# A change to a kernel

A Trainium2 kernel in raw Bass. Each change is traced through the code before it is run; then its result is given, and at the end why.

## The inputs

From the reference program:

~~~python
D_MODEL = 1024
BATCH = 1
SEQ = 256
DEPTH = 1
HEAD_DIM = 64
MOBA_HEADS = 8
MOBA_BLOCK = 256
MOBA_TOPK = 3
MOBA_Q_CHUNK = 16
SWA_Q_HEADS = 8
SWA_KV_HEADS = 2
SWA_WINDOW = 128
MEM_LEN = 256
XATTN_HEADS = 4
XATTN_HEAD_DIM = 128
N_GROUPS = 4
EXPERTS_PER_GROUP = 8
EXPERT_TOPK = 2
D_EXPERT = 256
RMS_EPS = 1e-6
NEG = -1e30
MOBA_WIDTH = MOBA_HEADS * HEAD_DIM
SWA_Q_WIDTH = SWA_Q_HEADS * HEAD_DIM
SWA_KV_WIDTH = SWA_KV_HEADS * HEAD_DIM
IN_SPLITS = (MOBA_WIDTH, MOBA_WIDTH, MOBA_WIDTH,
             SWA_Q_WIDTH, SWA_KV_WIDTH, SWA_KV_WIDTH,
             D_MODEL, D_MODEL)
IN_WIDTH = sum(IN_SPLITS)
kernel_name = "hybrid_moba_swa_gated_hiermoe"
_drawn_inputs = setup_inputs
def setup_inputs(seed: int = 0) -> dict:
    key = jax.random.key(seed)
    ks = jax.random.split(key, 24)
    L, D = DEPTH, D_MODEL
    f32 = jnp.float32
    nrm = lambda k, shape, fan_in: jax.random.normal(k, shape, f32) * (fan_in ** -0.5)
    gain = lambda k, shape: 1.0 + 0.02 * jax.random.normal(k, shape, f32)
    return {
        "x": jax.random.normal(ks[0], (BATCH, SEQ, D), f32),
        "mem": jax.random.normal(ks[1], (BATCH, MEM_LEN, D), f32),
        "mix_norm_g": gain(ks[2], (L, D)),
        "w_in": nrm(ks[3], (L, D, IN_WIDTH), D),
        "moba_out_w": nrm(ks[4], (L, MOBA_WIDTH, D), MOBA_WIDTH),
        "swa_out_w": nrm(ks[5], (L, SWA_Q_WIDTH, D), SWA_Q_WIDTH),
        "swa_sinks": 0.5 * jax.random.normal(ks[6], (L, SWA_Q_HEADS), f32),
        "mix_out_w": nrm(ks[7], (L, D, D), D),
        "xattn_norm_g": gain(ks[8], (L, D)),
        "mem_norm_g": gain(ks[9], (L, D)),
        "xattn_wq": nrm(ks[10], (L, D, XATTN_HEADS * XATTN_HEAD_DIM), D),
        "xattn_wkv": nrm(ks[11], (L, D, 2 * XATTN_HEADS * XATTN_HEAD_DIM), D),
        "xattn_wo": nrm(ks[12], (L, XATTN_HEADS * XATTN_HEAD_DIM, D), XATTN_HEADS * XATTN_HEAD_DIM),
        "ffn_norm_g": gain(ks[13], (L, D)),
        "router_group_w": nrm(ks[14], (L, D, N_GROUPS), D),
        "router_group_b": 0.01 * jax.random.normal(ks[15], (L, N_GROUPS), f32),
        "router_expert_w": nrm(ks[16], (L, D, N_GROUPS * EXPERTS_PER_GROUP), D),
        "router_expert_b": 0.01 * jax.random.normal(ks[17], (L, N_GROUPS * EXPERTS_PER_GROUP), f32),
        "expert_w_gate": nrm(ks[18], (L, N_GROUPS, EXPERTS_PER_GROUP, D, D_EXPERT), D),
        "expert_w_up": nrm(ks[19], (L, N_GROUPS, EXPERTS_PER_GROUP, D, D_EXPERT), D),
        "expert_w_down": nrm(ks[20], (L, N_GROUPS, EXPERTS_PER_GROUP, D_EXPERT, D), D_EXPERT),
        "final_norm_g": gain(ks[21], (D,)),
    }
def setup_inputs(seed=0):
    import zlib
    import numpy as np
    out = dict(_drawn_inputs(seed))
    spreads = {}
    factors = {'xattn_norm_g': 8.0,
     'mem_norm_g': 8.0,
     'router_group_b': 200.0,
     'router_expert_b': 42.488,
     'final_norm_g': 20.814,
     'ffn_norm_g': 8.0}
    for name, (base, spread) in spreads.items():
        noise = np.random.default_rng([zlib.crc32(name.encode()), seed]).standard_normal(out[name].shape)
        drawn = base * np.exp(spread * noise) if base else spread * noise
        out[name] = __import__('jax').numpy.asarray(drawn.astype(out[name].dtype))
    for name, factor in factors.items():
        out[name] = (out[name] * factor).astype(out[name].dtype)
    return out
~~~

## The kernel

This version passes the check below. Parts that the changes do not touch are left out, as marked.

~~~python
from contextlib import ExitStack
import concourse.bass as bass
from concourse import mybir
P = 128
class HalvesByK:
    def __init__(self, first, second, each):
        self.parts, self.each = (first, second), each
    def __getitem__(self, index):
        part, k = divmod(index[1], self.each)
        return self.parts[part][(index[0], k, *index[2:])]
def hybrid_layer(nc, x, mem, mix_norm_g, w_in, moba_out_w, swa_out_w, swa_sinks, mix_out_w, xattn_norm_g,
                 mem_norm_g, xattn_wq, xattn_wkv, xattn_wo, ffn_norm_g, router_group_w, router_group_b,
# ... lines 13 to 17 left out
    T, D = x.shape[1], x.shape[2]
    TT, KD = T // P, D // P
# ... lines 20 to 25 left out
    NE, FE = NG * EPG, expert_w_gate.shape[4]
    KF = FE // P
    WIN = 32
    QE = P // WIN
    QUADS = NE // QE
    ROUNDS = T // WIN
    EPS, NEG, BIG = 1e-6, -1e30, -3e38
    UNLISTED = 1000
    CW = 256
# ... lines 35 to 84 left out
    GU_CHUNKS, MOE_CHUNKS = KD, KD + KF * 2
    PAIR_CHUNKS = 2 * MOE_CHUNKS
    ROUND_PAIRS = QUADS // 2
    SLOTS = 24
    LAST_QUAD = 1
    def slot_of_chunk(i):
        return i % SLOTS
# ... lines 92 to 104 left out
    with ctx:
# ... lines 106 to 162 left out
        slots = [slot_pairs[s // 2][:, s % 2 * 2048:(s % 2 + 1) * 2048] for s in range(SLOTS)]
# ... lines 164 to 170 left out
        xg = sb("xg", [P, TT, D], F32, xn_at)
# ... lines 172 to 177 left out
        hidT = sb("hidT", [P, KF, P], F32, own + 2048)
        selwT = sb("selwT", [P, T], F32, own + 4096)
        sel = sb("sel", [P, TT, QE, WIN], F32, own + 5120)
# ... lines 181 to 187 left out
        fin_rows = sb("fin_rows", [P, TT, D], F32, slot_at[0])
        fin_half = sb("fin_half", [P, TT, 512], F32, slot_at[1])
        fin_g = sb("fin_g", [P, D], F32, slot_at[2])
        y1_last = sb("y1_last", [P, 512], F32, slot_at[3])
        g_row = sb("g_row", [1, D], F32, slot_at[4])
        ones_row = sb("ones_row", [1, P], F32, slot_at[5])
# ... lines 194 to 211 left out
        picked, both = small("picked", [P, TT, 2, NE], F32R), small("both", [P, TT, NE], F32R)
# ... lines 213 to 224 left out
        mean_sq = sb("mean_sq", [P, 4 + 1, TT, 2], F32)
        mean_eps, rnorm = (sb(n, [P, 4 + 1, TT], F32) for n in ("mean_eps", "rnorm"))
# ... lines 227 to 239 left out
        PJ, SC, PT, PO = ([ctx.enter_context(nc.psum_tensor(f"{n}{i}", [P, 512], F32)) for i in range(2)]
                          for n in ("proj", "score", "probt", "attno"))
        LOGIT, LISTED, COUNTS = SC[0], SC[1], PT[0]
        ACC = ((PO[0], PJ[1]), (PO[1], PT[1]))
        HID_T, SEL_T = PT[0][:, 0:KF * P], SC[1][:, 0:T]
        LAST_UP = PT[0][:, FE:2 * FE]
        LAST_Y1 = (SC[1][:, 0:CW], PT[0][:, 0:CW])
        NT_BANKS = (PT[0], PT[1], SC[0], SC[1])
        VA_BANKS, VX_BANKS, XT_BANKS = PO, PT, PJ
        MIX_BANKS = (PO, SC)
        MERGE_BANKS = ((PJ, PO), (PT, SC))
        MG_BANKS = (PJ[0], PJ[1], PT[0], SC[0])
        NT_BANKS3 = (SC[0], SC[1], PT[1])
        LAST_NT, LAST_XO = (PO[1], SC[1]), (PT[0], PJ[1])
        LOGITS_T = PJ[0]
        def sem(name):
            return ctx.enter_context(nc.semaphore(name))
        x_in = [sem(f"x_in{t}") for t in range(TT)]
        mem_in, first_gain_in, gain_in, small_in, wr_in, fin_in, gm_in = (
            sem(n) for n in ("mem_in", "first_gain_in", "gain_in", "small_in", "wr_in", "fin_in", "gm_in"))
        w_first_in, hi_part, lo_part = (sem(n) for n in ("w_first_in", "hi_part", "lo_part"))
        w_in_sem = [sem(f"w_loaded{i}") for i in range(NW)]
        moe_in = [sem(f"moe_loaded{i}") for i in range(SLOTS)]
        ends_in = [sem(f"first_and_last_loaded{c}") for c in range(MOE_CHUNKS)]
        LAST_LANDED = 48
        last_cols_in = sem("last_columns_loaded")
        c_ident, c_ones, c_misc, c_gain, c_sink = (
            sem(n) for n in ("c_ident", "c_ones", "c_misc", "c_gain", "c_sink"))
        c_gain_ps = sem("c_gain_ps")
        hi_done, lo_done, half_done, ev_act, ev_dve = (
            sem(n) for n in ("hi_done", "lo_done", "half_done", "ev_act", "ev_dve"))
        sq_done, ms_done, rs_done, xn_done, row_ps, row_set = (
            sem(n) for n in ("sq_done", "ms_done", "rs_done", "xn_done", "row_ps", "row_set"))
        nt_ps, nt_hi, nt_lo = (sem(n) for n in ("nt_ps", "nt_hi", "nt_lo"))
        s_ps, s_bias, s_max, s_exp, s_inv, s_norm, pt_ps, pt_sb, pv_ps, mix_hi, mix_lo = (
            sem(n) for n in ("s_ps", "s_bias", "s_max", "s_exp", "s_inv", "s_norm", "pt_ps", "pt_sb", "pv_ps",
                             "mix_hi", "mix_lo"))
        gate_tile_ps = sem("gate_tile_ps")
        sig_done, mg_part, mg_sum, mg_ps, mg_hi, mg_lo = (
            sem(n) for n in ("sig_done", "mg_part", "mg_sum", "mg_ps", "mg_hi", "mg_lo"))
        xscale_set = sem("xscale_set")
        xs_ps, xs_max, xs_exp, xs_inv, xs_norm, xpt_ps, xpt_act, xpt_dve, xpv_ps, ox_hi, ox_lo = (
            sem(n) for n in ("xs_ps", "xs_max", "xs_exp", "xs_inv", "xs_norm", "xpt_ps", "xpt_act", "xpt_dve",
                             "xpv_ps", "ox_hi", "ox_lo"))
        fin_g_ps, fin_g_set, ones_row_set = (sem(n) for n in ("fin_g_ps", "fin_g_set", "ones_row_set"))
        h3_act, h3_dve, r_ew, r_weight, r_posm, r_slots, w_step, logits_ps = (
            sem(n) for n in ("h3_act", "h3_dve", "r_ew", "r_weight", "r_posm", "r_slots", "w_step", "logits_ps"))
        r_step, r_top, r_exp, r_mask, pos_ps, trips_set = (
            sem(n) for n in ("r_step", "r_top", "r_exp", "r_mask", "pos_ps", "trips_set"))
        sel_made, gather_ps, moe_x_sb, selT_ps, selT_sb, chunk_used, silu_done, hid_done = (
            sem(n) for n in ("sel_made", "gather_ps", "moe_x_sb", "selT_ps", "selT_sb", "chunk_used",
# ... lines 291 to 297 stand in the diff
        slots_moved = sem("slots_moved")
        xg_done, res_copied = sem("xg_done"), sem("res_copied")
        back_ps = [[sem(f"back_ps{t}{half}") for half in range(2)] for t in range(TT)]
        fin_xg, fin_act, fin_dve, out_done = (sem(n) for n in ("fin_xg", "fin_act", "fin_dve", "out_done"))
        block = ctx.enter_context(nc.Block())
        MEM_NORM, X2_NORM, X3_NORM, FINAL_NORM = 1, 2, 3, 4
        V1 = last["vx"]
        def sq_count(n, t):
            return 2 * n + t + 1 if n in (0, MEM_NORM) else 4 + 4 * (n - X2_NORM) + 3 + t
        STEPS = HEADS + 3
        FIRST_UNDER = 6
        XS_BANKS = (SC[0], SC[1], PO[0], PO[1])
# ... lines 310 to 316 left out
        def _(sp):
# ... lines 318 to 324 left out
            def load_whole(i, quad):
                s, c, e0 = slot_of_chunk(i), i % MOE_CHUNKS, quad * QE
                if c < GU_CHUNKS:
                    e, j = divmod(c, 2)
                    src = whole_v[j][:, bass.ds(e0 + e, 1), :]
                else:
                    src = whole_down_v[:, bass.ds(e0 + c - GU_CHUNKS, 1), :]
                sp.dma_start(slots[s][:].unsqueeze(1), src).then_inc(moe_in[s], 16)
            def load_gate_or_up(c, s, e0, arrived):
                kh, j, pair = c // QE, c // 2 % 2, c % 2
                dst = slots[s][:].rearrange("p (e n) -> p e n", e=2)
                for i in range(2):
                    e = e0 + 2 * pair + i
                    sp.dma_start(dst[:, i:i + 1], (wg_v, wu_v)[j][kh, :, e:e + 1, :]).then_inc(arrived, 16)
            def load_down_pair(c, s, e0, arrived):
                kt, pair = divmod(c - GU_CHUNKS, 2)
                dst = slots[s][:].rearrange("p (e d) -> p e d", e=2)
                for i in range(2):
                    e = e0 + 2 * pair + i
                    sp.dma_start(dst[:, i:i + 1], wd_v[kt, :, e:e + 1, :]).then_inc(arrived, 16)
            def load_first(i):
                if i >= MOE_CHUNKS:
                    load_whole(i, 1)
                elif i < GU_CHUNKS:
                    sp.dma_start(slots[i][:].rearrange("p (e n) -> p e n", e=QE), first_v[i % 2][i // 2, :, 0:QE, :])\
                        .then_inc(ends_in[i], 16)
                else:
                    load_down_pair(i, i, 0, ends_in[i])
            def load_last(c):
                s, e0 = slot_of_chunk(LAST_QUAD * MOE_CHUNKS + c), NE - QE
                if c < GU_CHUNKS:
                    load_gate_or_up(c, s, e0, ends_in[c])
                else:
                    half, kt = divmod(c - GU_CHUNKS, KF)
                    parts = 2 if c == MOE_CHUNKS - 1 else 1
                    width = 512 // parts
                    for i in range(parts):
                        col = half * 512 + i * width
                        dst = slots[s][:, i * QE * width:(i + 1) * QE * width].rearrange("p (e d) -> p e d", e=QE)
                        sp.dma_start(dst, wd_v[kt, :, e0:e0 + QE, col:col + width])\
                            .then_inc(last_cols_in if i else ends_in[c], 16)
# ... lines 366 to 424 left out
            more = sp.value_load(trips[0:1, 0:1], min_val=ROUND_PAIRS - 2, max_val=ROUND_PAIRS * ROUNDS - 2)
# ... lines 426 to 429 left out
            for c in range(MOE_CHUNKS):
                sp.wait_ge(chunk_used, more * PAIR_CHUNKS + user_before(3 * MOE_CHUNKS + c))
                load_last(c)
            sp.wait_ge(fin_act, 1)
            for t, half, scaled in ((0, 0, 1), (0, 1, 2), (1, 1, 3)):
                cols = slice(half * 512, (half + 1) * 512)
                sp.wait_ge(fin_dve, scaled)
                sp.dma_start(out[0, t * P:(t + 1) * P, cols], fin_rows[:, t, cols]).then_inc(out_done, 16)
            sp.wait_ge(out_done, 16 * 2 * TT)
        @block.gpsimd
        def _(pool):
# ... lines 441 to 471 left out
            def inverse_root(n):
                for t in range(TT):
                    pool.wait_ge(ms_done, 2 * n + t + 1)
# ... lines 475 to 504 left out
            for t in range(TT):
# ... lines 506 to 510 left out
                pool.tensor_tensor(wboth[:, t], wboth[:, t], wfirst[:, t], ALU.add).then_inc(r_weight, 1)
            inverse_root(FINAL_NORM)
        @block.scalar
        def _(act):
# ... lines 515 to 523 left out
            def squares(n, src, t, half, junk=xn):
                cols = slice(half * 512, (half + 1) * 512)
                act.activation(junk[:, t, cols], src, ACT.Square, scale=float(D) ** -0.5,
                               accum_out=mean_sq[:, n, t, half:half + 1]).then_inc(sq_done, 1)
            def whole_squares(n, rows, t):
                act.activation(xn[:, t], rows[:, t], ACT.Square, scale=float(D) ** -0.5,
                               accum_out=mean_sq[:, n, t, 0:1]).then_inc(sq_done, 1)
            def row_squares(n, rows, t, half):
                act.activation(PO[0][:], rows[:, t, half * 512:(half + 1) * 512], ACT.Square, scale=float(D) ** -0.5,
                               accum_out=mean_sq[:, n, t, half:half + 1]).then_inc(sq_done, 1)
                act.wait_ge(sq_done, 5 + 4 * (n - X2_NORM) + 2 * half + t)
            def unit_hi(n, hi, u):
                act.wait_ge(nt_ps, 4 * n + u + 1)
                for i in range(2):
                    k = 2 * u + i
                    op = act.activation(hi[:, k], NT_BANKS[u][:, i * T:(i + 1) * T], ACT.Copy,
                                        scale=gains[:, n, k:k + 1])
# ... lines 541 to 557 left out
            def evacuate_values():
                act.wait_ge(half_done, 2 * last["va"] + 2)
                for t in range(TT):
                    act.wait_ge(rs_done, t + 1)
                    act.activation(va[:, t], VA_BANKS[t][:], ACT.Copy, scale=rnorm[:, 0, t:t + 1]).then_inc(ev_act, 1)
            def exponentials(j):
                b = j % 2
                act.wait_ge(s_max, s_max_count(j))
                for tt in range(TT):
                    cols = slice(0, P) if tt == 0 else slice(P, SK)
                    for hh in range(2):
                        i = 2 * tt + hh
                        act.activation(scores[:, b, hh, cols], scores[:, b, hh, cols], ACT.Exp,
                                       bias=nmax[:, b, tt, hh:hh + 1], accum_out=rsum[:, b, i:i + 1]).then_inc(s_exp, 1)
# ... lines 572 to 599 left out
            for c in range(FIRST_UNDER):
# ... lines 601 to 607 left out
                if c == 0:
                    act.wait_ge(mem_in, 16)
                    act.wait_ge(sq_done, TT)
# ... lines 611 to 668 left out
            for half in range(2):
                for t in range(TT):
                    row_squares(X2_NORM, xres, t, half)
            step(at["qx"])
            step(last["qx"])
            def xexponentials(h):
                act.wait_ge(xs_max, 2 * h + 2)
                for tt in range(TT):
                    act.activation(xprob[:, h, tt], XS_BANKS[h][:, tt * T:(tt + 1) * T], ACT.Exp,
                                   scale=xscale[:, tt:tt + 1], bias=xnmax[:, h, tt:tt + 1],
                                   accum_out=xsum[:, h, tt:tt + 1]).then_inc(xs_exp, 1)
# ... lines 680 to 699 left out
            def h3_out(u):
                act.wait_ge(nt_ps, 4 * X3_NORM + u + 1)
# ... lines 702 to 705 left out
            for t in range(TT):
                row_squares(X3_NORM, xres, t, 0)
            h3_out(2)
            for t in range(TT):
                act.wait_ge(ev_dve, evac_count(NC - 1) + t)
                row_squares(X3_NORM, xres, t, 1)
            act.wait_ge(logits_t_ps, 1)
            act.activation(logits_t[:], LOGITS_T[:, 0:P], ACT.Copy).then_inc(logits_t_set, 1)
            for t in range(TT):
                act.wait_ge(rs_done, 2 * X3_NORM + t + 1)
                if t:
                    act.wait_ge(logits_ps, 1)
                for h in range(2):
# ... lines 719 to 721 left out
                    act.activation(dst, src, ACT.Copy, scale=rnorm[:, X3_NORM, t:t + 1]).then_inc(xg_done, 1)
            act.wait_ge(r_top, 2)
            for t in range(TT):
                act.activation(g_exp[:, t], g_log[:, t, 0:NG], ACT.Exp, bias=g_neg[:, t:t + 1],
                               accum_out=g_sum[:, t:t + 1]).then_inc(r_exp, 1)
            for t in range(TT):
                act.activation(e2[:, t:t + 1], e_top[:, t, 1:2], ACT.Exp, bias=e_neg[:, t:t + 1]).then_inc(r_exp, 1)
            def expert_quad(n, gate_chunks=GU_CHUNKS):
                act.wait_ge(chunk_used, n * MOE_CHUNKS + gate_chunks)
                act.activation(hid[:], PJ[0][:, 0:FE], ACT.Silu).then_inc(silu_done, 1)
                act.wait_ge(hidT_ps, n + 1)
                act.activation(hidT[:], HID_T.rearrange("p (k s) -> p k s", k=KF), ACT.Copy).then_inc(hidT_sb, 1)
                act.wait_ge(y0_ps, n + 1)
                act.activation(y0_sb[:], SC[0][:], ACT.Copy).then_inc(y_act, 1)
            expert_quad(0)
            act.wait_ge(trips_set, 1)
            more = act.value_load(trips[0:1, 0:1], min_val=ROUND_PAIRS - 2, max_val=ROUND_PAIRS * ROUNDS - 2)
            with act.Fori(0, more + 1) as turn:
                expert_quad(turn * 2 + 1)
                expert_quad(turn * 2 + 2)
# ... lines 742 to 751 stand in the diff
                cols = slice(0, 512 if t else CW)
                act.activation(fin_rows[:, t, cols], fin_half[:, t, cols], ACT.Copy,
                               scale=rnorm[:, FINAL_NORM, t:t + 1]).then_inc(fin_act, 1)
            act.wait_ge(fin_act, TT)
            act.dma_start(out[0, P:T, 0:512], fin_rows[:, 1, 0:512]).then_inc(out_done, 16)
        @block.vector
        def _(dve):
            def means(n, t):
                dve.wait_ge(sq_done, sq_count(n, t))
                dve.tensor_scalar(mean_eps[:, n, t:t + 1], mean_sq[:, n, t, 0:1], mean_sq[:, n, t, 1:2], EPS,
                                  ALU.add, ALU.add).then_inc(ms_done, 1)
            def normalise(n, src, tiles=range(TT)):
                for t in range(TT):
                    means(n, t)
# ... lines 766 to 782 left out
            def bias_and_max(j):
# ... lines 784 to 787 left out
                for hh in range(2):
                    h = 2 * (j % PAIRS) + hh
                    dve.scalar_tensor_tensor(out=scores[:, b, hh], in0=dist[:, int(swa)], scalar=2.0 ** -(h + 1),
                                             in1=SC[hh][:, 0:SK], op0=ALU.mult, op1=ALU.add).then_inc(s_bias, 1)
# ... lines 792 to 796 left out
                if swa:
# ... lines 798 to 803 left out
                    dve.tensor_tensor(sink_arg[:, b].rearrange("p (t h) -> p t h", t=2), nmax[:, b],
                                      sinks[:, h:h + 2].unsqueeze(1).broadcast_to([P, 2, 2]), ALU.add)\
                        .then_inc(s_max, 1)
            sunk = [0]
            def inverse_sums(j):
                b = j % 2
                dve.wait_ge(s_exp, s_exp_count(j))
                if j >= PAIRS:
                    dve.tensor_tensor(rsum[:, b], rsum[:, b], sink_exp[:, b], ALU.add).then_inc(c_sink, 1)
# ... lines 813 to 819 left out
            def evacuate(c):
                k, i, src = kinds[c], kinds[:c].count(kinds[c]), PJ[c % 2]
                if k == "gate":
                    if i % 2:
                        ab, m = divmod(i // 2, 2)
                        dve.wait_ge(rs_done, TT)
                        for t in range(TT):
                            dve.wait_ge(*((half_done, 2 * c + 2) if t else (gate_tile_ps, i // 2 + 1)))
                            dve.tensor_scalar(gates[:, t, ab, m * 512:(m + 1) * 512], PJ[1 - t][:], rnorm[:, 0, t:t + 1],
# ... lines 829 to 833 left out
                if k in ("qa", "qb"):
                    op = dve.scalar_tensor_tensor(out=(qa if k == "qa" else qb)[:, 2 * i:2 * i + 2], in0=two,
                                                  scalar=float(HD) ** -0.5, in1=rows, op0=ALU.mult, op1=ALU.mult)
                elif k == "ka":
                    op = dve.tensor_tensor(ka[:, 2 * i:2 * i + 2], two, rows, ALU.mult)
                else:
                    for g in range(2):
                        for half in range(2):
                            dve.tensor_tensor(kb2[half * HD:(half + 1) * HD, g], src[g * HD:(g + 1) * HD, 0:T],
# ... lines 843 to 861 left out
            for c in range(FIRST_UNDER):
                split_lo(2 * c + 2)
                if c == 0:
                    for t in range(TT):
                        means(0, t)
# ... lines 867 to 929 left out
            def add_residual(src, col):
                dst = xres[:, :, col:col + CW]
                dve.tensor_tensor(dst, dst, src[:].rearrange("p (t n) -> p t n", t=TT), ALU.add).then_inc(ev_dve, 1)
            def add_mixed(banks, col):
                for t in range(TT):
                    dst = xres[:, t, col:col + 512]
                    dve.tensor_tensor(dst, dst, banks[t][:], ALU.add).then_inc(ev_dve, 1)
# ... lines 937 to 999 left out
            for m in range(3):
                c, half = at["xo"] + m // 2, m % 2
                dve.wait_ge(half_done, 2 * c + half + 1)
                add_residual((PT if half else PJ)[c % 2], m * CW)
            dve.wait_ge(nt_ps, 4 * X3_NORM + 2)
            dve.tensor_copy(h3T[1][:], NT_BANKS3[1][:].rearrange("p (k q) -> p k q", k=2)).then_inc(h3_dve, 1)
            def last_h3_out(t):
                tokens = slice(t * P, (t + 1) * P)
                dve.wait_ge(nt_ps, 4 * X3_NORM + 4 + t)
                dve.tensor_copy(h3T[3][:, :, tokens], LAST_NT[t][:].rearrange("p (k q) -> p k q", k=2)[:, :, tokens])\
                    .then_inc(h3_dve, 1)
            for t in range(TT):
# ... lines 1012 to 1015 left out
                dst = xres[:, t, 3 * CW:]
                dve.tensor_tensor(dst, dst, LAST_XO[t][:, 0:CW], ALU.add).then_inc(ev_dve, 1)
            for t in range(TT):
                last_h3_out(t)
                means(X3_NORM, t)
# ... lines 1021 to 1031 left out
            dve.wait_ge(rs_done, 2 * (X3_NORM + 1))
            dve.wait_ge(logits_ps, 1)
            for t in range(TT):
                mark([t], dve.scalar_tensor_tensor(out=g_log[:, t, 0:NG], in0=LOGIT[:, t * 64:t * 64 + NG],
                                                   scalar=rnorm[:, X3_NORM, t:t + 1], in1=br_all[:, 0:NG],
                                                   op0=ALU.mult, op1=ALU.add))
# ... lines 1038 to 1040 left out
            for t in range(TT):
                dve.scalar_tensor_tensor(out=logit[:, t], in0=LOGIT[:, t * 64 + NG:t * 64 + NG + NE],
                                         scalar=rnorm[:, X3_NORM, t:t + 1], in1=br_all[:, NG:NG + NE],
                                         op0=ALU.mult, op1=ALU.add)
# ... lines 1045 to 1051 left out
            mark(both_tiles, dve.scalar_tensor_tensor(out=e_log[:],
                                                      in0=other[:].unsqueeze(3).broadcast_to([P, TT, NG, EPG]),
                                                      scalar=BIG, in1=logit[:].rearrange("p t (g e) -> p t g e", g=NG),
                                                      op0=ALU.mult, op1=ALU.add))
# ... lines 1056 to 1066 left out
            dve.tensor_tensor(both[:], picked[:, :, 0].bitcast(F32), picked[:, :, 1].bitcast(F32), ALU.add)\
# ... lines 1068 to 1072 left out
            dve.scalar_tensor_tensor(out=posm[:], in0=LISTED[:, 0:TT * NE].rearrange("p (t e) -> p t e", t=TT),
                                     scalar=float(UNLISTED), in1=both[:].bitcast(F32), op0=ALU.add, op1=ALU.mult)\
                .then_inc(r_posm, 1)
            dve.wait_ge(r_posm, 1)
            iota_s = iota_place[:].unsqueeze(1).unsqueeze(1).broadcast_to([P, TT, QE, WIN])
            def one_hots(experts):
                dve.tensor_tensor(sel[:], posm[:, :, experts].unsqueeze(3).broadcast_to([P, TT, QE, WIN]),
                                  iota_s, ALU.is_equal).then_inc(sel_made, 1)
            one_hots(slice(0, QE))
# ... lines 1082 to 1085 left out
            mark(both_tiles, dve.tensor_scalar(over[:, 0:ROUNDS - 1], iota_e[:, 1:ROUNDS], float(WIN), cmax[:],
                                               ALU.mult, ALU.is_lt))
            after(both_tiles)
            mark(both_tiles, dve.tensor_reduce(nover[:], over[:, 0:ROUNDS - 1], axis=AX.X, op=ALU.add))
            after(both_tiles)
            dve.tensor_scalar(trips[:], nover[:], float(ROUND_PAIRS), float(ROUND_PAIRS - 2), ALU.mult, ALU.add).then_inc(trips_set, 1)
            dve.wait_ge(r_exp, 2 * TT)
            mark(both_tiles, dve.scalar_tensor_tensor(out=den[:], in0=e2[:], scalar=1.0, in1=g_sum[:], op0=ALU.add,
# ... lines 1094 to 1099 left out
            dve.wait_ge(r_ew, 1)
            def expert_quad(n, experts, next_experts=None, up=PJ[0][:, FE:2 * FE]):
                for u in range(4):
                    pair = slice(u % 2 * 2, u % 2 * 2 + 2)
                    dve.wait_ge(gather_ps, n * 4 + u + 1)
                    dve.tensor_tensor(moe_x[:, pair],
                                      SC[u % 2][:, 0:2 * P].rearrange("p (k s) -> p k s", k=2),
                                      gains_moe[:, u // 2, pair].unsqueeze(2)
                                      .broadcast_to([P, 2, P]), ALU.mult).then_inc(moe_x_sb, 1)
                dve.wait_ge(r_weight, TT)
                dve.tensor_tensor(sel[:], sel[:], wboth[:, :, experts].unsqueeze(3)
                                  .broadcast_to([P, TT, QE, WIN]), ALU.mult).then_inc(sel_made, 1)
# ... lines 1112 to 1121 stand in the diff
                dve.wait_ge(selT_ps, n + 1)
                dve.tensor_copy(selwT[:], SEL_T).then_inc(selT_sb, 1)
# ... lines 1124 to 1129 stand in the diff
                        dve.tensor_tensor(fin_half[:, t], ACC[t][0][:], fin_g[:, 0:512], ALU.mult).then_inc(fin_xg, 1)
                    for i in range(2):
                        dve.wait_ge(y1_ps, i + 1)
                        dve.tensor_copy(y1_last[:, i * CW:(i + 1) * CW], LAST_Y1[i]).then_inc(y1_sb_set, 1)
                    return
                dve.wait_ge(chunk_used, n * MOE_CHUNKS + MOE_CHUNKS)
                dve.tensor_copy(y1_sb[:], SC[1][:]).then_inc(y_dve, 1)
            def experts_of(quad):
                return bass.ds(quad * QE, QE)
            expert_quad(0, experts_of(0), experts_of(1))
            dve.wait_ge(trips_set, 1)
            more = dve.value_load(trips[0:1, 0:1], min_val=ROUND_PAIRS - 2, max_val=ROUND_PAIRS * ROUNDS - 2)
            with dve.Fori(0, more + 1) as turn:
                quads = [(turn * 2 + i) % QUADS for i in range(1, 4)]
                for i in range(2):
# ... lines 1145 to 1152 stand in the diff
                if t == 0:
                    dve.tensor_scalar(fin_rows[:, 0, CW:512], fin_half[:, 0, CW:], rnorm[:, FINAL_NORM, 0:1], None,
                                      ALU.mult).then_inc(fin_dve, 1)
                dve.scalar_tensor_tensor(out=fin_rows[:, t, 512:], in0=ACC[t][1][:], scalar=rnorm[:, FINAL_NORM, t:t + 1],
                                         in1=fin_g[:, 512:], op0=ALU.mult, op1=ALU.mult).then_inc(fin_dve, 1)
        @block.tensor
        def _(pe):
            def transpose_unit(banks, src, u, t):
                for i in range(2):
                    k = 2 * u + i
                    op = pe.transpose(banks[u][:, i * T + t * P:i * T + (t + 1) * P], src[:, t, k * P:(k + 1) * P],
# ... lines 1164 to 1178 left out
            def product(ps, a, b, start, stop):
                pe.matmul(ps, a[0], b[0], start=start, stop=False, skip_group_check=True)
                pe.matmul(ps, a[0], b[1], start=False, stop=False, skip_group_check=True)
                return pe.matmul(ps, a[1], b[0], start=False, stop=stop, skip_group_check=True)
            def half_chunk(g, hi, lo, ready=None, before=0, tiles=1):
# ... lines 1184 to 1186 left out
                ps = PT[c % 2] if own and h else PJ[c % 2]
# ... lines 1188 to 1193 left out
                for k in range(HK):
                    if ready is not None and k % tiles == 0:
# ... lines 1196 to 1209 left out
            def wide_quarter(g, banks, hi, lo, ready=None):
# ... lines 1211 to 1213 left out
                if ready is not None:
# ... lines 1215 to 1226 left out
            def gate_quarter(g):
# ... lines 1228 to 1230 left out
                for t in range(TT):
                    if i == 0:
                        pe.wait_ge(ev_dve, evac_count(at["gate"] + 2 * p - 1) - 1 + t)
                    for k in range(2):
                        X = [v[:, 2 * i + k, t * P:(t + 1) * P] for v in (hT_hi, hT_lo)]
                        op = product(PJ[1 - t][:], X, W[k], i == 0 and k == 0, i == 3 and k == 1)
# ... lines 1237 to 1262 left out
            def pair_scores(j):
# ... lines 1264 to 1268 left out
                for tt in range(TT):
                    for hh in range(2):
                        rows = slice(hh * HD, (hh + 1) * HD)
                        keys = kb2[rows, (2 * i + hh) // 4] if swa else ka[rows, i]
                        if tt == 0:
                            op = pe.matmul(SC[hh][:, 0:P], q[rows, i, 0:P], keys[:, 0:P], start=True, stop=True)
# ... lines 1275 to 1428 left out
            def last_xo_tile(t):
                b = (X + 3) % NS
                for k in range(HK):
                    op = product(LAST_XO[t][:, 0:CW], [v[:, k, t * P:(t + 1) * P] for v in (oxT_hi, oxT_lo)],
# ... lines 1433 to 1441 left out
            def logits_pair(u):
                for i in range(2):
                    for t in range(TT):
                        op = pe.matmul(LOGITS_T[t * 64:t * 64 + NG + NE, 0:P], wrg[:, 2 * u + i],
                                       h3T[u][:, i, t * P:(t + 1) * P], start=u == 0 and i == 0, stop=u == 3 and i == 1,
                                       skip_group_check=True)
# ... lines 1448 to 1464 left out
            def copy_residual(t, half, cols=slice(0, 512)):
                return pe.matmul(ACC[t][half][:, cols], ident[:], xres[:, t, half * 512:(half + 1) * 512][:, cols],
                                 start=cols.start == 0, stop=True, skip_group_check=True)
            pe.wait_ge(sq_done, sq_count(X3_NORM, TT - 1))
            copy_residual(0, 0, slice(0, CW))
            pe.wait_ge(logits_t_set, 1)
            pe.transpose(LOGIT[:, 0:P], logits_t[:], ident[:]).then_inc(logits_ps, 1)
            copy_residual(0, 0, slice(CW, 512))
# ... lines 1473 to 1477 left out
            for i in range(2):
                pe.matmul(listed, below_r[:], picked[:, :, i], start=i == 0, stop=False, skip_group_check=True)
            for i in range(2):
                op = pe.matmul(LISTED[:, NE:2 * NE], ones_r[:], picked[:, 0, i], start=False, stop=i == 1,
                               skip_group_check=True)
# ... lines 1483 to 1487 left out
            def gather_pair(u):
                for k in range(2 * u, 2 * u + 2):
                    for t in range(TT):
                        op = pe.matmul(SC[u % 2][:, (k % 2) * P:(k % 2 + 1) * P], xg[:, t, k * P:(k + 1) * P],
                                       sel[:, t].rearrange("p e s -> p (e s)"), start=t == 0, stop=t == TT - 1)
                op.then_inc(gather_ps, 1)
            def gather(half):
                gather_pair(2 * half)
                gather_pair(2 * half + 1)
# ... lines 1497 to 1499 left out
            def gate_up_first():
                for c in range(GU_CHUNKS):
                    pair, j = divmod(c, 2)
                    pe.wait_ge(ends_in[c], 16)
# ... lines 1504 to 1507 left out
                        gather_pair(pair + 1)
                    w = slots[c][:].rearrange("p (e r f) -> p e r f", e=QE, r=FIRST_RUN)
                    for r in range(FIRST_RUN):
                        k = FIRST_RUN * pair + r
                        for e in range(QE):
                            op = pe.matmul(PJ[0][e * WIN:(e + 1) * WIN, j * FE:(j + 1) * FE],
                                           moe_x[:, k % 4, e * WIN:(e + 1) * WIN], w[:, e, r], start=c == 0 and r == 0,
                                           stop=k == KD - 1, skip_group_check=True)
                    op.then_inc(chunk_used, 1)
            def gate_up_by_columns(q, n, arrived, up):
                for kh in range(KH):
# ... lines 1519 to 1530 stand in the diff
                            k = kh * RUN + r
                            if k % 2 == 0:
                                pe.wait_ge(moe_x_sb, n * 4 + k // 2 + 1)
                            for e in range(QE):
                                s = slot_of_chunk(q * MOE_CHUNKS + kh * QE + 2 * j + e // 2)
                                w = slots[s][:].rearrange("p (e r f) -> p e r f", e=2, r=RUN)
                                op = pe.matmul((PJ[0][:, 0:FE], up)[j][e * WIN:(e + 1) * WIN],
                                               moe_x[:, k % 4, e * WIN:(e + 1) * WIN], w[:, e % 2, r],
                                               start=k == 0 and (j == 0 or q == LAST_QUAD), stop=k == KD - 1,
                                               skip_group_check=True)
                                if r == RUN - 1 and e % 2 == 1:
                                    op.then_inc(chunk_used, 1)
            def gate_up_whole(q, n, arrived):
                for c in range(GU_CHUNKS):
                    i = q * MOE_CHUNKS + c
                    pe.wait_ge(moe_in[slot_of_chunk(i)], arrived)
                for k in range(KD):
# ... lines 1548 to 1551 left out
                    for e in range(QE):
                        pair = slot_pairs[slot_of_chunk(q * MOE_CHUNKS + 2 * e) // 2]
                        op = pe.matmul(PJ[0][e * WIN:(e + 1) * WIN, :].rearrange("p (j f) -> p j f", j=2),
# ... lines 1555 to 1559 left out
            def transposes(n, hid_columns):
                pe.wait_ge(sel_made, n * 2 + 2)
                for t in range(TT):
                    op = pe.transpose(SEL_T[:, t * P:(t + 1) * P], sel[:, t].rearrange("p e s -> p (e s)"), ident[:])
                op.then_inc(selT_ps, 1)
                pe.wait_ge(hid_done, n + 1)
                for k in range(KF):
                    op = pe.transpose(HID_T[:, k * P:(k + 1) * P], hid_columns[:, k], ident[:])
                op.then_inc(hidT_ps, 1)
            hid_halves = hid[:].rearrange("p (k f) -> p k f", k=KF)
            hid_by_rows = hid[:].rearrange("p (f k) -> p k f", k=KF)
            def down_product(half, kt, e, weights):
                return pe.matmul(SC[half][e * WIN:(e + 1) * WIN, :], hidT[:, kt, e * WIN:(e + 1) * WIN], weights,
                                 start=kt == 0, stop=kt == KF - 1)
            def down_pairs(q, half, kt):
                for e in range(QE):
                    s = slot_of_chunk(q * MOE_CHUNKS + GU_CHUNKS + 2 * kt + e // 2)
                    col = (e % 2) * D + half * 512
                    op = down_product(half, kt, e, slots[s][:, col:col + 512])
                    if half == 1 and e % 2 == 1:
                        op.then_inc(chunk_used, 1)
                return op
            def down_whole(q, half, kt):
                for e in range(QE):
                    s = slot_of_chunk(q * MOE_CHUNKS + GU_CHUNKS + e)
                    col = kt * D + half * 512
                    op = down_product(half, kt, e, slots[s][:, col:col + 512])
# ... lines 1587 to 1600 stand in the diff
                    col = (i * QE + e) * CW if kt else e * 512 + i * CW
                    op = pe.matmul(LAST_Y1[i][e * WIN:(e + 1) * WIN], hidT[:, kt, e * WIN:(e + 1) * WIN],
# ... lines 1603 to 1610 stand in the diff
            def results(n):
                pe.wait_ge(y_act, n + 1)
                back_to_tokens(0, 0)
                back_to_tokens(1, 0)
                pe.wait_ge(y_dve, n + 1)
                for t in range(TT):
                    back_to_tokens(t, 1)
                pe.wait_ge(sel_made, n * 2 + 3)
                gather(0)
            def first_quad():
                gate_up_first()
                pe.wait_ge(trips_set, 1)
                more = pe.value_load(trips[0:1, 0:1], min_val=ROUND_PAIRS - 2, max_val=ROUND_PAIRS * ROUNDS - 2)
                transposes(0, hid_halves)
                pe.wait_ge(hidT_sb, 1)
                for c in range(GU_CHUNKS, GU_CHUNKS + 2):
                    pe.wait_ge(ends_in[c], 32)
                down_pairs(0, 0, 0)
                pe.wait_ge(selT_sb, 1)
                down_pairs(0, 1, 0)
                for c in range(GU_CHUNKS + 2, MOE_CHUNKS):
                    pe.wait_ge(ends_in[c], 32)
                down_pairs(0, 0, 1).then_inc(y0_ps, 1)
                down_pairs(0, 1, 1)
                results(0)
                return more
            def whole_quad(q, n, arrived):
                gate_up_whole(q, n, arrived)
                transposes(n, hid_by_rows)
                pe.wait_ge(hidT_sb, n + 1)
                for c in range(GU_CHUNKS, MOE_CHUNKS):
                    i = q * MOE_CHUNKS + c
                    pe.wait_ge(moe_in[slot_of_chunk(i)], arrived)
                down_whole(q, 0, 0)
                pe.wait_ge(selT_sb, n + 1)
                down_whole(q, 1, 0)
                down_whole(q, 0, 1).then_inc(y0_ps, 1)
                down_whole(q, 1, 1)
# ... lines 1649 to 1659 stand in the diff
                pe.wait_ge(ends_in[GU_CHUNKS + KF], LAST_LANDED)
                down_last_columns(0, 0)
# ... lines 1662 to 1674 stand in the diff
                whole_quad(0, turn * 2 + 2, turn * 16 + 16)
            last_quad(more * 2 + 3)
_INS = ["x", "mem", "mix_norm_g", "w_in", "moba_out_w", "swa_out_w", "swa_sinks", "mix_out_w", "xattn_norm_g",
        "mem_norm_g", "xattn_wq", "xattn_wkv", "xattn_wo", "ffn_norm_g", "router_group_w", "router_group_b",
        "router_expert_w", "router_expert_b", "expert_w_gate", "expert_w_up", "expert_w_down", "final_norm_g"]
_OUTS = [((1, 256, 1024), "float32")]
def kernel(**inputs):
    import numpy as _np
    import concourse.bacc as _bacc
    from concourse import mybir as _mybir
    from concourse.bass_utils import run_bass_kernel_spmd as _run
# ... lines 1686 to 1691 left out
    for i, (shape, dtype) in enumerate(_OUTS):
# ... lines 1693 to 1698 left out
~~~

## The check

Each version is built for the chip and then run in the instruction-level simulator with its race detector on. The run must end, and the outputs must be finite and agree with the reference within bounds. A version can fail by a data race, a semaphore race, a deadlock, NaN or inf, wrong values, a read of memory that it has not written, or a refusal by the build. The simulator fills memory that was never written with NaN and refuses most reads of bytes that still belong to an earlier tile. The race detector takes semaphore waits and drains, with what follows from them, as order. Queue order serves between TensorE's matmuls and transposes, except in the row-tile case below; on another engine it does not order a compute instruction's write after an earlier compute instruction's read, whatever the distance. It also counts as data races, when nothing orders them, two engines on one PSUM bank and 32-partition quadrant, reads included; two matmuls from different row tiles of one tiling mode into one bank and quadrant; and two Pool instructions in which different Q7 cores both read or both write the same 16 partitions, the cores being counted from each operand's start partition. A wait on an engine's compute instruction covers its earlier compute instructions. Most reads of SBUF or PSUM bytes last written under another tensor's name are refused, padding included.

## Change 1, to the kernel above

~~~diff
--- before.py
+++ after.py
@@ -291,7 +291,7 @@
                              "silu_done", "hid_done"))
         hidT_ps, hidT_sb, y_act, y_dve, y0_ps = (
             sem(n) for n in ("hidT_ps", "hidT_sb", "y_act", "y_dve", "y0_ps"))
-        y1_ps, y1_sb_set = sem("y1_ps"), sem("y1_sb_set")
+        y1_ps, y1_sb_set, fin_sums = sem("y1_ps"), sem("y1_sb_set"), sem("fin_sums")
         vx_set = sem("vx_set")
         xo_tile_ps, logits_t_ps, logits_t_set = sem("xo_tile_ps"), sem("logits_t_ps"), sem("logits_t_set")
         vb_set = sem("vb_set")
@@ -742,10 +742,17 @@
             act.wait_ge(chunk_used, more * PAIR_CHUNKS + 3 * MOE_CHUNKS)
             act.dma_start(g_row[:], final_norm_g.rearrange("(a n) -> a n", a=1)).then_inc(fin_in, 16)
             expert_quad(more * 2 + 3, GU_CHUNKS - 2)
-            for half in range(2):
-                for t in range(TT):
-                    act.wait_ge(back_ps[t][half], more * 2 + 4)
-                    squares(FINAL_NORM, ACC[t][half][:], t, half, fin_rows)
+            def last_squares(t, i, out):
+                act.wait_ge(back_ps[t][1], more * 2 + 4 + i)
+                act.activation(fin_rows[:, t, 512 + i * CW:512 + (i + 1) * CW], ACC[t][1][:, i * CW:(i + 1) * CW],
+                               ACT.Square, scale=float(D) ** -0.5, accum_out=out).then_inc(sq_done, 1)
+            for t in range(TT):
+                act.wait_ge(back_ps[t][0], more * 2 + 4)
+                squares(FINAL_NORM, ACC[t][0][:], t, 0, fin_rows)
+            for t in range(TT):
+                last_squares(t, 0, mean_sq[:, FINAL_NORM, t, 1:2])
+            for t in range(TT):
+                last_squares(t, 1, mean_sq[:, 0, t, 0:1])
             for t in range(TT):
                 act.wait_ge(fin_xg, t + 1)
                 act.wait_ge(rs_done, 2 * FINAL_NORM + t + 1)
@@ -1112,10 +1119,6 @@
                 dve.tensor_scalar(posm[:, :, experts], posm[:, :, experts], -float(WIN), None, ALU.add)\
                     .then_inc(slots_moved, 1)
                 dve.wait_ge(slots_moved, n + 1)
-                if next_experts is None:
-                    for h in range(2):
-                        dve.wait_ge(fin_g_ps, h + 1)
-                        dve.tensor_copy(fin_g[:, h * 512:(h + 1) * 512], SC[h][:]).then_inc(fin_g_set, 1)
                 dve.wait_ge(silu_done, n + 1)
                 dve.wait_ge(chunk_used, n * MOE_CHUNKS + GU_CHUNKS)
                 dve.tensor_tensor(hid[:], hid[:], up, ALU.mult).then_inc(hid_done, 1)
@@ -1124,6 +1127,9 @@
                 if next_experts is not None:
                     one_hots(next_experts)
                 if next_experts is None:
+                    for h, bank in enumerate((PJ[0], SC[1])):
+                        dve.wait_ge(fin_g_ps, h + 1)
+                        dve.tensor_copy(fin_g[:, h * 512:(h + 1) * 512], bank[:]).then_inc(fin_g_set, 1)
                     dve.wait_ge(fin_g_set, 2)
                     for t in range(TT):
                         dve.wait_ge(sq_done, sq_count(X3_NORM, TT - 1) + t + 1)
@@ -1145,8 +1151,16 @@
                     expert_quad(turn * 2 + i + 1, experts_of(quads[i]), experts_of(quads[i + 1]))
             dve.memset(ones_row[:], 1.0).then_inc(ones_row_set, 1)
             expert_quad(more * 2 + 3, experts_of(QUADS - 1), up=LAST_UP)
-            for t in range(TT):
-                means(FINAL_NORM, t)
+            squared = sq_count(X3_NORM, TT - 1)
+            for t in range(TT):
+                dve.wait_ge(sq_done, squared + TT + t + 1)
+                dve.tensor_scalar(mean_eps[:, 0, t:t + 1], mean_sq[:, FINAL_NORM, t, 0:1], mean_sq[:, FINAL_NORM, t, 1:2],
+                                  EPS, ALU.add, ALU.add).then_inc(fin_sums, 1)
+            for t in range(TT):
+                dve.wait_ge(fin_sums, t + 1)
+                dve.wait_ge(sq_done, squared + 2 * TT + t + 1)
+                dve.tensor_tensor(mean_eps[:, FINAL_NORM, t:t + 1], mean_eps[:, 0, t:t + 1], mean_sq[:, 0, t, 0:1],
+                                  ALU.add).then_inc(ms_done, 1)
             dve.wait_ge(fin_xg, 1)
             for t in range(TT):
                 dve.wait_ge(rs_done, 2 * FINAL_NORM + t + 1)
@@ -1519,12 +1533,6 @@
                     if kh == 1:
                         gather(1)
                     for j in range(2):
-                        if q == LAST_QUAD and kh and j:
-                            pe.wait_ge(fin_in, 16)
-                            pe.wait_ge(ones_row_set, 1)
-                            for h in range(2):
-                                pe.matmul(SC[h][:], ones_row[:], g_row[:, h * 512:(h + 1) * 512], start=True, stop=True)\
-                                    .then_inc(fin_g_ps, 1)
                         for pair in range(2):
                             pe.wait_ge(arrived[kh * QE + 2 * j + pair], LAST_LANDED)
                         for r in range(RUN):
@@ -1587,14 +1595,16 @@
                     if half == 1 and kt == KF - 1:
                         op.then_inc(chunk_used, 1)
                 return op
-            def down_first_columns():
-                for kt in range(KF):
-                    c = GU_CHUNKS + kt
-                    pe.wait_ge(ends_in[c], LAST_LANDED)
-                    w = slots[slot_of_chunk(LAST_QUAD * MOE_CHUNKS + c)]
-                    for e in range(QE):
-                        op = down_product(0, kt, e, w[:, e * 512:(e + 1) * 512])
+            def down_first_columns(kt):
+                c = GU_CHUNKS + kt
+                pe.wait_ge(ends_in[c], LAST_LANDED)
+                w = slots[slot_of_chunk(LAST_QUAD * MOE_CHUNKS + c)]
+                for e in range(QE):
+                    op = down_product(0, kt, e, w[:, e * 512:(e + 1) * 512])
                 return op
+            def spread_gains(bank, half):
+                pe.matmul(bank[:], ones_row[:], g_row[:, half * 512:(half + 1) * 512], start=True, stop=True)\
+                    .then_inc(fin_g_ps, 1)
             def down_last_columns(i, kt):
                 w = slots[slot_of_chunk(LAST_QUAD * MOE_CHUNKS + GU_CHUNKS + KF + kt)]
                 for e in range(QE):
@@ -1603,8 +1613,10 @@
                                    w[:, col:col + CW], start=kt == 0, stop=kt == KF - 1)
                 return op
             def back_last_columns(t, i):
-                return pe.matmul(ACC[t][1][:, i * CW:(i + 1) * CW], selwT[:, t * P:(t + 1) * P],
-                                 y1_last[:, i * CW:(i + 1) * CW], start=False, stop=True, skip_group_check=True)
+                pe.wait_ge(y1_sb_set, i + 1)
+                pe.matmul(ACC[t][1][:, i * CW:(i + 1) * CW], selwT[:, t * P:(t + 1) * P],
+                          y1_last[:, i * CW:(i + 1) * CW], start=False, stop=True, skip_group_check=True)\
+                    .then_inc(back_ps[t][1], 1)
             def back_to_tokens(t, half):
                 pe.matmul(ACC[t][half][:], selwT[:, t * P:(t + 1) * P], (y0_sb, y1_sb)[half][:], start=False,
                           stop=True, skip_group_check=True).then_inc(back_ps[t][half], 1)
@@ -1649,11 +1661,16 @@
                 results(n)
             def last_quad(n):
                 gate_up_by_columns(LAST_QUAD, n, ends_in, LAST_UP)
+                transposes(n, hid_halves)
+                pe.wait_ge(fin_in, 16)
+                pe.wait_ge(ones_row_set, 1)
+                spread_gains(PJ[0], 0)
+                pe.wait_ge(hidT_sb, n + 1)
+                down_first_columns(0)
+                pe.wait_ge(selT_sb, n + 1)
+                spread_gains(SC[1], 1)
+                down_first_columns(1).then_inc(y0_ps, 1)
                 pe.wait_ge(fin_g_set, 2)
-                transposes(n, hid_halves)
-                pe.wait_ge(hidT_sb, n + 1)
-                down_first_columns().then_inc(y0_ps, 1)
-                pe.wait_ge(selT_sb, n + 1)
                 pe.wait_ge(y_act, n + 1)
                 back_to_tokens(0, 0)
                 back_to_tokens(1, 0)
@@ -1662,13 +1679,12 @@
                 down_last_columns(1, 0)
                 pe.wait_ge(ends_in[MOE_CHUNKS - 1], LAST_LANDED)
                 down_last_columns(0, 1).then_inc(y1_ps, 1)
+                back_last_columns(0, 0)
                 pe.wait_ge(last_cols_in, 16)
                 down_last_columns(1, 1).then_inc(y1_ps, 1)
+                back_last_columns(1, 0)
                 for t in range(TT):
-                    for i in range(2):
-                        pe.wait_ge(y1_sb_set, i + 1)
-                        op = back_last_columns(t, i)
-                    op.then_inc(back_ps[t][1], 1)
+                    back_last_columns(t, 1)
             more = first_quad()
             with pe.Fori(0, more + 1) as turn:
                 whole_quad(1, turn * 2 + 1, turn * 16 + 16)
~~~

### Trace

1. Hunks in order.
   - Hunk 1 adds semaphore `fin_sums`.
   - Hunk 2 (ACT): the first halves are squared as before. The second halves, `ACC[t][1]`, are squared in 256-column pieces, waiting on `back_ps[t][1]` at `more * 2 + 4 + i`. Piece 1 accumulates into `mean_sq[:, 0, t, 0:1]`.
   - Hunks 3 and 4 (DVE): the `fin_g` copies move from before the `hid` product to after the `selwT` copy. The source banks become `PJ[0]` and `SC[1]`.
   - Hunk 5 (DVE): the final means become two steps through `mean_eps[:, 0]` and `fin_sums`.
   - Hunk 6 (PE): the gain spread leaves `gate_up_by_columns`.
   - Hunk 7 (PE): `down_first_columns` takes `kt`, and `spread_gains` is new.
   - Hunk 8 (PE): `back_last_columns` waits on `y1_sb_set` and increments `back_ps[t][1]` itself.
   - Hunks 9 and 10 (PE): `last_quad` is reordered, with back products placed between down products.

2. Constants. `KD` = 8 and `KF` = 2, so `GU_CHUNKS` = 8, `MOE_CHUNKS` = 12, `PAIR_CHUNKS` = 24. The banks are ACC[0] = (PO0, PJ1), ACC[1] = (PO1, PT1), `SEL_T` = SC1[:, 0:256], `HID_T` = PT0[:, 0:256], `LAST_UP` = PT0[:, 256:512], and `LAST_Y1` = SC1[:, 0:256] and PT0[:, 0:256].

3. Does `spread_gains(PJ[0], 0)` overwrite gate results still being read? ACT reads PJ0 for Silu and then increments `silu_done`. DVE waits on it before `hid_done`, and `transposes` waits `hid_done, n + 1` ahead of the spread. DVE reads `up` from PT0, not PJ0. The PJ0 write is ordered.

4. Are the spread's operands ready? `pe.wait_ge(fin_in, 16)` covers `g_row`, and `ones_row_set` covers the memset. ACT issues the `g_row` load after `chunk_used` reaches more*24 + 36, before its `expert_quad`. DVE issues the memset before its own last quad. Neither depends on later PE work, so these waits cannot form a cycle.

5. Does the second spread hit SC1 during the `selwT` copy? `pe.wait_ge(selT_sb, n + 1)` stands before `spread_gains(SC[1], 1)`, and that increment is on the copy itself. The gather's SC readers were finished earlier, because the gate/up products wait `moe_x_sb` up to n*4 + 4. `down_first_columns(0)` in SC0 rests on the same wait, and on `hidT_sb` for its operand.

6. DVE side of `fin_g`: the copy from PJ0 waits `fin_g_ps` 1 and the copy from SC1 waits 2. PE reaches both spreads after `hid_done` and `selT_sb`, which DVE posts before these waits. PE then waits `fin_g_set` 2 before `down_last_columns(0, 0)` reuses SC1. ACT's read of `HID_T` in PT0 is covered by `hidT_sb` before `down_last_columns(1, 0)`. No deadlock and no overlap here.

7. Weight arrivals: `ends_in[8]` and `ends_in[9]` get 32 from the first down-pair loads and 16 from the last, 48 in all, which is `LAST_LANDED`. `ends_in[11]` likewise gets 48, and `last_cols_in` gets 16. The counts hold.

8. `sq_done`: `sq_count(3, 1)` = 4 + 4 + 3 + 1 = 12. The final first-half squares give 13 and 14, piece 0 gives 15 and 16, and piece 1 gives 17 and 18. DVE waits 13 and 14 before `fin_half` reads ACC[t][0], which orders ACT and DVE on PO0 and PO1. The new means wait 12 + 2 + t + 1 = 15, 16 and then 17, 18. These match.

9. Is reusing `mean_sq[:, 0, t, 0:1]` and `mean_eps[:, 0, t]` legal? Both were filled and consumed for the first norm. ACT waited `rs_done, t + 1` in `evacuate_values`, long after DVE read those sums. The body of Pool's `inverse_root` is partly left out, so its exact read of `mean_eps` is not shown, but `rs_done` follows `ms_done` there. The new DVE read of `mean_eps[:, 0]` waits `fin_sums`. Operands are `[P, 1]` in SBUF, which VectorE accepts.

10. `back_ps[t][1]` values. Quads n = 0 .. more*2 + 2 each post one increment, giving more*2 + 3. In the last quad, `back_last_columns(t, 0)` brings more*2 + 4 and `back_last_columns(t, 1)` brings more*2 + 5. ACT's waits `more * 2 + 4 + i` match. With more = 6, these are 15 before the last quad, then 16 and 17.

11. Can PE stall at `y1_sb_set` 1? DVE reaches that copy after `fin_g_set`, `sq_done` 14 and `y1_ps` 1. The squares need only the two `back_to_tokens(t, 0)` products, issued earlier. DVE proceeds and PE goes on.

12. Bank use on ACC[0][1] = PJ1. PE's tail is: `back_last_columns(0, 0)` writes PJ1[:, 0:256] and posts 16 (more = 6); then `pe.wait_ge(last_cols_in, 16)`; `down_last_columns(1, 1)` into PT0; `back_last_columns(1, 0)` into PT1[:, 0:256]; then `back_last_columns(0, 1)` into PJ1[:, 256:512]. ACT, on seeing 16, runs `last_squares(0, 0, ...)` and reads PJ1[:, 0:256]. The columns are disjoint but the bank and all four quadrants are shared. The Trainium skill's PSUM page says that a collision goes by bank and quadrant whatever the columns. Is the read ordered before the later write?

13. Waits on PE between those two writes are `last_cols_in` 16 (a DMA), `y1_sb_set` 1 and `y1_sb_set` 2. `y1_sb_set` 2 comes from DVE's copy of PT0 after `y1_ps` 2. Before it, DVE has waited on `sq_done` only up to 14, the first-half squares. The square of PJ1[:, 0:256] is increment 15, first awaited by DVE after `expert_quad` returns. PE itself never waits on `sq_done` in this tail. So nothing places ACT's read before PE's write of the same bank, and the read's own wait of 16 does not place it after increment 17 either. The pair is unordered.

14. The same holds at t = 1: ACT reads PT1[:, 0:256] after value 16 on `back_ps[1][1]`, while PE writes PT1[:, 256:512] after only `y1_sb_set` 2. Before the change, the single increment followed both column halves, so ACT could not start in between.

15. The second-half read by DVE (`in0=ACC[t][1][:]`) follows `rs_done`, which follows the new means and `sq_done` 17 and 18, so that reader is ordered. Its `fin_rows` output also follows ACT's scratch writes by that chain. The output values would be right if the accesses never met.

16. Weighing: the spread moves, load counts, sums and semaphore cycles all close. What remains is ACT's read of half a bank beside PE's write of the other half, on PJ1 and again on PT1, with no wait between. It exists on every execution as an unordered pair, and the check counts it as a data race. Nothing earlier in the changed code fails, so the forecast is a PSUM bank conflict.

Verdict before the run: it fails with a data race (chance of passing: 4 in 100).

### Result

The version failed with a data race.

~~~text
PsumBankConflict: PSUM bank conflict (core 0): PE WRITE(proj1) and the earlier Activation READ(proj1) both use PSUM bank 1, partitions 0-31, and nothing orders them: the earlier instruction is Activation instruction #242 and engine PE is only synchronized with Activation instructions through #241.
Prior Instruction I-1267 : ACT Activation wait:S[back_ps01]>=R[Activation_tmp_1256] out=[dt.float32@fin_rows_121_set+512:[[2048, 128], [1, 256]], dt.float32@mean_sq_157_set+17:[[20, 128], [1, 1]]] in=[dt.float32@proj1_set:[[512, 128], [1, 256]], 0, 0.03125, 0] func=ActivationFunctionType.Square  update:S[sq_done]++1
Current Instruction I-4159 :  PE Matmult wait:S[y1_sb_set]>=2 out=[dt.float32@proj1_set+256:[[512, 128], [1, 256]]] in=[dt.float32@y1_last_124_set+256:[[512, 128], [1, 256]], dt.float32@selwT_112_set:[[256, 128], [1, 128]]] start_tensor_calc=False stop_tensor_calc=True tile_size=(128, 128) tile_position=(0, 0)  update:S[back_ps01]++1
~~~

## Trying a fix

Steps 12 and 13 found it: proj1 is `PJ[1]`, Activation #242 is the first `last_squares(0, 0, ...)`, and I-4159 is `back_last_columns(0, 1)`. Step 14 names the twin on `PT[1]`. A repair can make PE wait for `sq_done` 15 and 16 before those two writes.

~~~diff
--- before.py
+++ after.py
@@ -1685,4 +1685,5 @@
                 back_last_columns(1, 0)
                 for t in range(TT):
+                    pe.wait_ge(sq_done, sq_count(X3_NORM, TT - 1) + TT + t + 1)
                     back_last_columns(t, 1)
             more = first_quad()
~~~

The waits are 15 and 16, the increments on the piece 0 squares of PJ1 and PT1, so each read ends before its bank's second write. The squares need only `back_ps[t][1]` at `more * 2 + 4`, posted earlier on PE for both tiles, so no cycle forms. The read of piece 1 still waits one count more. The remaining risk is a fault hidden behind this one, in the reused sums or left-out lines. Chance of passing: 91 in 100.

The patched version passed the check.

The pass confirms that waits for `sq_done` 15 and 16 order both reads of piece 0 before the later matmuls, and the check finds no second fault behind this one; the patched version was not run on a chip. The patch cures the fault. It holds each second write until the piece 0 square of its bank is done, which the rule allows as one of the two orders; the write then also comes after the first-half squares, which stand ahead in ACT's queue. The early start on half a bank is kept. Waiting in ACT's `last_squares` for `more * 2 + 5` on both pieces would also order them, but would end the early start on half a bank.

## Why change 1 failed

The rule that decides is the Trainium skill's PSUM page: two engines must be kept apart by bank and 32-partition quadrant, disjoint columns included. Before the change, one increment of `back_ps[t][1]`, posted after the last write into the bank, kept ACT out. The page says that overlapping accesses raise `PSUM_COLLISION` and mostly give the reader wrong data, so a chip would be exposed whenever timing makes them meet. No chip run shows it.

The trace in hindsight. Steps 12 and 13 decided it. Step 14's second pair on `PT[1]` is not in the message, but the code bears it out, and the patched version orders it through `sq_done` 16. Recounts agree: 12 from `sq_count(X3_NORM, TT - 1)`, 48 for `LAST_LANDED`, `more * 2 + 3` earlier increments of `back_ps[t][1]`. Step 9 rested on the left-out body of `inverse_root`. The patched version keeps the reuse of `mean_sq[:, 0, t, 0:1]` and `mean_eps[:, 0, t:t + 1]`, and its pass agrees with that step. It also keeps the moved gain spread and the early back products, and the check reports no fault in them.

To carry over. When a completion signal is split so that a reader on another engine may start on part of a PSUM bank, check that every later matmul into that bank and quadrant waits for the read, or that the read waits for the last write; disjoint columns are no protection.
